# A change to a kernel

A Trainium2 kernel in raw Bass. Each change is traced through the code before it is run; then its result is given, and at the end why.

## The inputs

From the reference program:

~~~python
D_MODEL = 1024
BATCH = 1
SEQ = 512
DEPTH = 1
DEC_BATCH = 8
DEC_SEQ = 1
PAST_LEN = 2048
PAGE_SIZE = 128
N_META = 16
M_HEADS = 4
M_DK = D_MODEL // (2 * M_HEADS)
M_DV = D_MODEL // (2 * M_HEADS)
M_WIDTH = M_HEADS * M_DV
M_CHUNK = 64
A_HD = 64
A_HEADS = D_MODEL // (2 * A_HD)
A_KV_HEADS = 2
A_GROUP = A_HEADS // A_KV_HEADS
A_WIDTH = A_HEADS * A_HD
WINDOW = 128
A_BLOCK = 128
MIX_WIDTH = M_WIDTH + A_WIDTH
REL_BUCKETS = 32
REL_MAX_DIST = 128
N_EXPERTS = 32
TOP_K = 4
D_FF = D_MODEL
SWIGLU_LIMIT = 7.0
SWIGLU_ALPHA = 1.702
MOE_BLOCK = 256
DN_ALPHA = (2.0 * DEPTH) ** 0.25
DN_BETA = (8.0 * DEPTH) ** -0.25
LN_EPS = 1e-5
IN_WIDTHS = (M_HEADS * M_DK, M_HEADS * M_DK, M_WIDTH, M_WIDTH, M_HEADS, M_HEADS,
             A_WIDTH, A_KV_HEADS * A_HD, A_KV_HEADS * A_HD)
N_IN = sum(IN_WIDTHS)
F32 = jnp.float32
kernel_name = 'hymba_mlstm_swa_moe_decode_step'
~~~

The reference program's inputs, by name, type and shape:

~~~text
x_prompt: float32 [1, 512, 1024]
x_sample: float32 [8, 1, 1024]
cache_swa_k: float32 [1, 8, 128, 2, 64]
cache_swa_v: float32 [1, 8, 128, 2, 64]
state_mlstm_C: float32 [1, 8, 4, 128, 128]
state_mlstm_n: float32 [1, 8, 4, 128]
state_mlstm_m: float32 [1, 8, 4]
meta_tokens: float32 [16, 1024]
rel_bias: float32 [32, 8]
w_in: float32 [1, 1024, 2824]
b_igate: float32 [1, 4]
b_fgate: float32 [1, 4]
attn_sinks: float32 [1, 8]
g_mlstm_out: float32 [1, 512]
g_attn_out: float32 [1, 512]
w_out: float32 [1, 1024, 1024]
ln1_g: float32 [1, 1024]
ln1_b: float32 [1, 1024]
w_router: float32 [1, 1024, 32]
b_router: float32 [1, 32]
w_moe1: float32 [1, 32, 1024, 2048]
b_moe1: float32 [1, 32, 2048]
w_moe2: float32 [1, 32, 1024, 1024]
b_moe2: float32 [1, 32, 1024]
ln2_g: float32 [1, 1024]
ln2_b: float32 [1, 1024]
~~~

## The kernel

This version passes the check below. Parts that the changes do not touch are left out, as marked.

~~~python
from contextlib import ExitStack
import numpy as np
import concourse.bass as bass
from concourse import mybir
ALU = mybir.AluOpType
ACT = mybir.ActivationFunctionType
F32 = mybir.dt.float32
I32 = mybir.dt.int32
U32 = mybir.dt.uint32
AX = mybir.AxisListType.X
P = 128
D = 1024
KT = D // P
SEQ, NS, NM = 512, 8, 16
NT = SEQ // P
# ... lines 16 to 21 left out
E, TOPK = 32, 4
GROUPS = (4, 2, 3, 2, 3, 2, 3, 2)
ROUND = len(GROUPS)
# ... lines 25 to 32 left out
AHEAD = E
# ... lines 34 to 44 left out
LISTG = 20
# ... lines 46 to 69 left out
    for tt in range(NT + 1):
# ... lines 71 to 91 left out
UNIT_BANK = [u % BANKS_A if u < EARLY_UNITS else 6 + (u - EARLY_UNITS) % 2 for u in range(len(PLAN))]
# ... lines 93 to 104 left out
        return max(unit_index(kind, c, tt) for tt in range(NT + 1)) + 1
# ... lines 106 to 115 left out
    use = sum(g < len(XBUF[b]) and XBUF[b][g] == XBUF[a % ROUND][g] for b in range(a % ROUND + 1))
    per = XUSE[XBUF[a % ROUND][g]]
    return j * (16 * per) + 16 * (per * (a // ROUND) + use)
PRIME = 2
def scattered_before(j, a, g):
    use = sum(g < GROUPS[i] for i in range(a)) if a >= 0 else -(g < GROUPS[a])
    return j * (16 * YUSE[g]) + 16 * (PRIME + use)
class Chain:
    def __init__(self, eng, sem):
        self.eng, self.sem, self.count, self.base, self.start, self.per_round = eng, sem, {}, {}, {}, {}
    def __call__(self, ins, sem=None, wait=True):
        s = self.sem if sem is None else sem
# ... lines 128 to 143 left out
def decoder_layer(nc, x_prompt, x_sample, cache_k, cache_v, st_C, st_n, st_m, meta, rel_bias, w_in, b_ig, b_fg,
# ... lines 145 to 149 left out
    table = nc.dram_tensor("token_lists", (E, 32, LISTG, 4), F32).ap()
# ... lines 151 to 158 left out
    with ctx:
        def sb(name, n, dt=F32):
            return ctx.enter_context(nc.sbuf_tensor(name, [P, n], dt))
        def sem(name):
            return ctx.enter_context(nc.semaphore(name))
        ring = ctx.enter_context(nc.sbuf_tensor("ring", [P, RING, 2048], F32))
        X = ctx.enter_context(nc.sbuf_tensor("X", [P, NT + 1, D], F32))
# ... lines 166 to 173 left out
        cst = ctx.enter_context(nc.sbuf_tensor("cst", [P, 4, P], F32))
        ident, strict, causal, ones = (cst[:, i, :] for i in range(4))
# ... lines 176 to 238 left out
        keyr, keyg, hot = (vf[0:E, 704 + E * i:704 + E * (i + 1)] for i in range(3))
        keyc0, keyc, rankc = (vf[0:E, 800 + i:801 + i] for i in range(3))
# ... lines 241 to 245 left out
        x1T = vf[:, 1472:2496].rearrange("p (k n) -> p k n", k=KT)
# ... lines 247 to 295 left out
        tokid = sml(5)
        cadd, prime = sml(2), sml(4 * PRIME, 1)
        lists = [sml(2 * n).bitcast(I32).rearrange("p (g c) -> p g c", c=2) for n in GROUPS[0:4]]
        raw = [sml(4 * n).rearrange("p (g w) -> p g w", w=4) for n in GROUPS[0:4]]
        lists, raw = ([v[a % 4][:, 0:GROUPS[a], :] for a in range(ROUND)] for v in (lists, raw))
        cntf = sml(32)
        ovf, cum, key, rank, cap, capq = (sml(32, 1) for _ in range(6))
        tabf = knf[0:1, 1024 + 2 * OVER * E:1024 + 2 * OVER * E + 2 * (AHEAD + OVER)].rearrange("p (c j) -> p c j", c=2)
        tabi = ctx.enter_context(nc.sbuf_tensor("tabi", [1, 2 * (AHEAD + OVER) + 1], I32))
        tab = tabi[:, 0:2 * (AHEAD + OVER)].rearrange("p (c j) -> p c j", c=2)
        n_extra = tabi[0:1, 2 * (AHEAD + OVER):2 * (AHEAD + OVER) + 1]
        PS = ctx.enter_context(nc.psum_tensor("PS", [P, 8, 512], F32))
        def bank(i):
            return PS[:, i, :]
        def heads(b0):
            return PS[:, b0:b0 + 2, :].rearrange("p b (h c) -> p (b h) c", c=256)[:, :, 0:DV + 1]
# ... lines 312 to 315 left out
        unit_mm, unit_act, unit_dve, dve_chain, act_chain = (sem(n) for n in ("unit_mm", "unit_act", "unit_dve", "dve_chain", "act_chain"))
# ... lines 317 to 325 left out
        ln_pow, x1_done, x1_mm, x1_cp = (sem(n) for n in ("ln_pow", "x1_done", "x1_mm", "x1_cp"))
        lg_mm, lg_done, iota_done, top_done = (sem(n) for n in ("lg_mm", "lg_done", "iota_done", "top_done"))
        gexp_done, sel_ready, rank_mm, order_ready, extra_ready = (sem(n) for n in ("gexp_done", "sel_ready", "rank_mm", "order_ready", "extra_ready"))
        place_ready, table_set, table_out, idx_ready = (sem(n) for n in ("place_ready", "table_set", "table_out", "idx_ready"))
        count_mm, order_hot, order_mm = (sem(n) for n in ("count_mm", "order_hot", "order_mm"))
        list_in = [sem("list_in0"), sem("list_in1")]
# ... lines 332 to 338 left out
        s_abc, s_scaled, gt_ready = sem("s_abc"), sem("s_scaled"), sem("gt_ready")
# ... lines 340 to 346 left out
        def landed_w2(j, a, c):
            return j * 8 * ROUND + (BEFORE[W2[a % 2][c]] + 16 * (a // 2 + 1))
        @block.sync
        def _(sp):
            for tt in range(NT):
                sp.dma_start(X[:, tt, :], xp[:, tt, :]).then_inc(x_in[tt], 16)
            sp.wait_ge(zeroed, 1)
            sp.dma_start(X[0:NS, NT, :], x_sample.rearrange("b o d -> (b o) d")).then_inc(x_in[NT], 16)
            sp.dma_start(X[META:SM, NT, :], meta).then_inc(x_in[NT], 16)
            for s, (kind, col) in enumerate(CHUNKS):
# ... lines 357 to 360 left out
                else:
                    first = 2 * (s - 7)
                    for m in range(2):
                        for kv in range(2):
                            a = col + HD * (first + m + G * kv)
# ... lines 366 to 371 left out
            def load_chunk(e, c, s):
                if c < 8:
                    sp.dma_start(slot(s), w1[0, bass.ds(e, 1), P * c:P * c + P, :].rearrange(
                        "e p n -> p (e n)")).then_inc(slot_in[s], 16)
                else:
                    d = c - 8
                    sp.dma_start(rowpair(s), w2[0, bass.ds(e, 1), 2 * P * d:2 * P * d + 2 * P, :].rearrange(
                        "e (p k) n -> p (e k) n", k=2)).then_inc(slot_in[s], 16)
            def load_bias(e):
                sp.dma_start(b1q[0:P:32, :], b1[0, bass.ds(e, 1), :].rearrange("e (t n) -> t (e n)", t=4)).then_inc(b1_in, 16)
# ... lines 382 to 389 left out
            for c in range(6, 12):
                load_chunk(0, c, (W1 + W2[0])[c])
            load_bias(0)
            sp.wait_ge(op_mm, 1 + 2 * NT)
            for c in range(2, 6):
# ... lines 395 to 404 stand in the diff
            load_list(0, 0, 0)
            sp.wait_ge(order_ready, 1)
            load_list(expert_at(1), 1, 1)
            def first_used(j, a, k):
                b = a % ROUND
                if k == 7:
                    sp.wait_ge(l1_mm, first_group(j, a + 1))
                elif k >= EARLY[b]:
                    sp.wait_ge(chunk_used, j * (10 * ROUND) + (10 * a + k + 1))
                else:
                    sp.wait_ge(chunk_used, j * (10 * ROUND) + (10 * a - 2 + k))
                sp.sem_inc(steps, 1)
            def second_used(j, a, c):
                if c == 3:
                    sp.wait_ge(l2_mm, first_group(j, a + 1))
                else:
                    sp.wait_ge(chunk_used, j * (10 * ROUND) + (10 * a + 8 + EARLY[(a + 1) % ROUND] + c))
                sp.sem_inc(steps, 1)
            def expert_loads(j, a):
                n = j * ROUND + a
                left = E - 1 - n if isinstance(n, int) else ROUND
                if left >= 1:
                    e1 = expert_at(n + 1)
                    for k in range(EARLY[a], 8):
                        first_used(j, a, k)
                        load_chunk(e1, k, W1[k])
                        if k == EARLY[a]:
# ... lines 432 to 437 left out
                            if left >= 3:
                                sp.wait_ge(y_done, first_group(j, a) + 2)
                                sp.sem_inc(steps, 1)
                                load_list(expert_at(n + 3), (a + 3) % ROUND, a + 3)
                if left >= 2:
                    e2 = expert_at(n + 2)
                    for k in range(EARLY[(a + 1) % ROUND]):
# ... lines 445 to 458 left out
            for a in range(ROUND):
                expert_loads(0, a)
            with sp.Fori(1, ROUNDS - 1) as j:
                for a in range(ROUND):
                    expert_loads(j, a)
            for a in range(ROUND):
# ... lines 465 to 467 left out
            with sp.Fori(0, OVER) as q:
                with sp.If(q < n_over):
                    sp.wait_ge(y_done, q * 4 + (PER * ROUNDS + 2))
                    sp.sem_inc(steps, 1)
                    sp.wait_ge(idx_ready, q + AHEAD)
                    sp.sem_inc(steps, 1)
                    e = expert_at(q + AHEAD)
                    load_list(e, 0, 0, sp.value_load(tab[0:1, 1, bass.ds(q + AHEAD, 1)], min_val=0, max_val=LISTG - 4))
# ... lines 476 to 482 left out
            for b in range(4):
                sp.wait_ge(y_out[b], n_over * 16 + 16 * (ROUNDS * YUSE[b] + PRIME))
# ... lines 485 to 504 left out
        def _(pool):
# ... lines 506 to 508 left out
            for i in range(4 * PRIME):
                dma(prime[0:1, i:i + 1], consts[0:1, 0:1]).then_inc(y_out[i % 4], 16)
            pool.wait_ge(zeroed, 3)
            dma(table.rearrange("e i g w -> i e (g w)"),
                blank.rearrange("p g w -> p (g w)").unsqueeze(1).to_broadcast([32, E, 4 * LISTG])).then_inc(table_set, 16)
            dma(rel_c, rel_consts).then_inc(rel_in, 16)
            dma(relt, rel_bias).then_inc(rel_in, 16)
            with nc.allow_non_contiguous_dma(reason="a few small columns"):
# ... lines 517 to 521 left out
                dma(sinkb, bass.AP(sinks.tensor, 0, [[0, P], [1, HA]])).then_inc(gb_in, 16)
                for kv in range(2):
                    for b in range(NS):
                        r0 = 32 * kv + G * b
                        dma(sks[r0:r0 + G, 0:1], bass.AP(sinks.tensor, G * kv, [[1, G], [1, 1]])).then_inc(gb_in, 16)
# ... lines 527 to 536 left out
            dma(band_dram, bass.AP(relx.tensor, relx.offset + P - 1, [list(relx.ap[0]), [-1, P], [1, 2 * P]])).then_inc(relw_out, 16)
# ... lines 538 to 556 left out
            for b in range(NS):
                Cb = Cst[:, H * b:H * b + H, :]
                nc.gpsimd.tensor_tensor(Cb, Cb, abc[:, b, :].unsqueeze(2).to_broadcast([P, H, DV]),
# ... lines 560 to 563 left out
            dma(br, bass.AP(b_router.tensor, 0, [[0, P], [1, E]])).then_inc(router_in, 16)
# ... lines 565 to 571 left out
            dma(lng, bass.AP(ln1_g.tensor, 0, [[0, P], [1, D]])).then_inc(ln_in, 16)
            dma(lnb, bass.AP(ln1_b.tensor, 0, [[0, P], [1, D]])).then_inc(ln_in, 16)
            link(nc.gpsimd.memset(powc, -0.5), wait=False)
            nc.gpsimd.iota(iota, [[1, E]], base=0, channel_multiplier=0, allow_small_or_imprecise_dtypes=True)
            nc.gpsimd.iota(tokid, [[P, NT + 1]], base=0, channel_multiplier=1,
# ... lines 577 to 589 left out
            def keep_rows(i):
# ... lines 591 to 593 left out
                dma(x1_dram[P * tt:P * tt + r, :], X[0:r, tt, :]).then_inc(x1_out, 16)
            def list_tokens(i):
                tt = TILES[i]
                r = NS if small(tt) else P
                pool.wait_ge(place_ready, i + 1)
# ... lines 599 to 612 left out
            dma(lng, bass.AP(ln2_g.tensor, 0, [[0, P], [1, D]])).then_inc(ln_in, 16)
            dma(lnb, bass.AP(ln2_b.tensor, 0, [[0, P], [1, D]])).then_inc(ln_in, 16)
# ... lines 615 to 662 left out
        def _(act):
            link = Chain(act, act_chain)
            def empty(kind, a, b):
# ... lines 666 to 670 left out
                src = bank(UNIT_BANK[u])
# ... lines 672 to 792 left out
            def weighted(group, a, g, free):
                act.wait_ge(l2_mm, group + (g + 1))
                act.wait_ge(y_out[g], free)
                nc.scalar.mul(ysb[g], bank(BANK0[a] + g)[:, 0:256], raw[a][:, g, 2:3]).then_inc(y_done, 1)
# ... lines 797 to 810 left out
            for tt in range(NT + 1):
                r = NS if small(tt) else P
                act.wait_ge(y_ready, tt + 1)
                act.dma_start(y_dram[P * tt:P * tt + r, :], X[0:r, tt, :]).then_inc(y_set, 16)
# ... lines 815 to 833 left out
        def _(pe):
            mm, tr = nc.tensor.matmul, nc.tensor.transpose
# ... lines 836 to 839 left out
            def unit(kind, a, b):
# ... lines 841 to 893 left out
                elif kind == "kaT":
                    if a == 0:
                        emptied_unit("kv", 0, NT)
                    for t in range(NT) if a == 0 else [NT]:
                        o = P * t if a == 0 else 0
                        ins = tr(dst[:, o:o + rows_of(t)], kva[0:rows_of(t), t, 0:P], ident[0:rows_of(t), 0:rows_of(t)])
                elif kind == "qs":
                    for h in range(H):
                        ins = tr(dst[0:NS, P * h:P * h + P], qmT[:, h, SEQ:SEQ + NS], ident)
                elif kind == "st":
                    for n in range(NT):
                        ins = mm(dst[:, P * n:P * n + P], kmT[:, a, P * n:P * n + P], qmT[:, a, P * n:P * n + P],
                                 start=True, stop=True)
                elif kind == "am":
                    pe.wait_ge(s_sel, 1)
                    ins = mm(dst[:, 0:NS * H], ones[0:NS, :], Asel.rearrange("p b h -> p (b h)"), start=True, stop=True)
                elif kind == "sk":
# ... lines 911 to 913 left out
                    for b4 in range(4):
                        ins = tr(dst[:, P * b4:P * b4 + P], cK[:, 4 * a + b4, :], ident)
                elif kind == "ss":
# ... lines 917 to 919 left out
                    for b8 in range(NS):
                        ins = mm(dst[:, G * b8:G * b8 + G], KTs[HD * a:HD * a + HD, b8, :],
                                 qaS[HD * a:HD * a + HD, :, b8], start=True, stop=True)
                elif kind == "sc":
                    emptied_unit("ss", 0, 0)
                    emptied_unit("ss", 1, 0)
                    ins = tr(dst[0:64, 0:P], STs, ident)
                elif kind == "sp":
                    pe.wait_ge(s_pn, 1)
                    ins = tr(dst[:, 0:64], SEx, ident[0:64, 0:64])
                elif kind == "so":
                    emptied_unit("sp", 0, 0)
                    pe.wait_ge(cv_in, 16)
                    for kv in range(2):
                        for b8 in range(NS):
                            o = 32 * kv + G * b8
                            ins = mm(dst[0:HD, o:o + G], cV[:, b8, HD * kv:HD * kv + HD], PTs[:, o:o + G], start=True, stop=True)
                elif kind == "nt":
                    pe.wait_ge(s_num, NS)
                    for h in range(H):
                        ins = tr(dst[0:NS, DV * h:DV * h + DV], NUMS[:, :, h], ident)
                elif kind == "sot":
                    emptied_unit("so", 0, 0)
                    for h in range(HA):
                        o = 32 * (h // G) + h % G
                        ins = tr(dst[0:NS, HD * h:HD * h + HD], OTs[:, o:o + 29:G], ident[0:HD, 0:HD])
                ins.then_inc(unit_mm, 1)
            def units_until(first, *key):
                last = unit_index(*key)
                for kind, a, b, who in PLAN[first:last + 1]:
# ... lines 950 to 954 left out
            mm(bank(7)[0:HA, 0:RELW], relt, rel_c[:, 0:RELW], start=True, stop=True).then_inc(rel_mm, 1)
# ... lines 956 to 960 left out
            def new_state(n, k_rows, wv):
                pe.wait_ge(wv_ready, n)
                for h in range(H):
                    ins = mm(heads(4)[:, h, :], k_rows[:, DV * h:DV * h + DV], wv[:, h, :], start=True, stop=True)
                ins.then_inc(state_mm, 1)
            def prompt_chunk(n):
# ... lines 967 to 970 left out
                for h in range(H):
                    mm(heads(0)[:, h, :], qmT[:, h, P * n:P * n + P], CT[:, h, :], start=True, stop=True)
                for h in range(H):
                    ins = mm(heads(2)[:, h, :], Pm[:, h, n, :], vaug[:, n, :].rearrange("p (h c) -> p h c", h=H)[:, h, :],
# ... lines 975 to 977 left out
            def sample_outer(b):
                pe.wait_ge(chunk_read, b // 2 + 1)
                pe.wait_ge(s_vm, b + 1)
                for h in range(H):
                    mm(bank(b % 2)[:, DV * h:DV * h + DV], vms[b % 2][:, DV * h:DV * h + DV], kn[0:NS, NT, DV * h:DV * h + DV],
                       start=True, stop=True)
                mm(bank(2 + b % 2), ident[0:NS, b:b + 1].to_broadcast([NS, P]), qs, start=True, stop=True).then_inc(s_outer, 1)
# ... lines 985 to 1006 left out
            for h in range(H):
                tr(bank(0)[:, DV * h:DV * h + DV], CT[:, h, 0:DV], ident)
            tr(bank(1)[0:H, 0:P], CT[:, :, DV], ident).then_inc(fin_mm, 1)
# ... lines 1010 to 1014 left out
            def scores(i):
# ... lines 1016 to 1018 left out
                for h in range(4 * half, 4 * half + 4):
# ... lines 1020 to 1022 left out
                    if n == 0:
                        mm(dst[:, 0:SM], q, kaT[pr, SEQ:COLS], start=True, stop=True)
                        ins = mm(dst[:, P:2 * P], q, kaT[pr, 0:P], start=True, stop=True)
                    else:
                        ins = mm(dst, q, kaT[pr, P * (n - 1):P * (n + 1)], start=True, stop=True)
                ins.then_inc(at_mm, 1)
            def turn_weights(i):
# ... lines 1030 to 1033 left out
                for h in range(4 * half, 4 * half + 4):
                    for kb in range(2):
                        m = 2 * h + kb
                        w = SM if n == 0 and kb == 0 else P
                        ins = tr(bank(4 + m // 4)[0:w, P * (m % 4):P * (m % 4) + P], Ssb[:, h, P * kb:P * kb + w], ident)
                ins.then_inc(at_tr, 1)
            def weighted_values(i):
# ... lines 1041 to 1043 left out
                for h in range(4 * half, 4 * half + 4):
# ... lines 1045 to 1047 left out
                    mm(dst, PTa[0:k0, 2 * h, :], prev, start=True, stop=False)
                    ins = mm(dst, PTa[:, 2 * h + 1, :], kva[:, n, v], start=False, stop=True)
# ... lines 1050 to 1060 left out
            def turn_rows(i):
# ... lines 1062 to 1068 left out
                for k in range(KT):
                    ins = tr(bank(k // 4)[:, P * (k % 4):P * (k % 4) + r], mix[0:r, tt, P * k:P * k + P], ident[0:r, 0:r])
                ins.then_inc(mt_mm, 1)
            def project(i, half):
# ... lines 1073 to 1077 left out
                if small(TILES[i]):
                    for k in range(KT):
                        if k % 2 == 0:
                            pe.wait_ge(slot_in[(s0 + k // 2) % STREAM], streamed(s0 + k // 2))
                        for t in range(4):
                            ins = mm(bank(2)[32 * t:32 * t + NS, 0:256], mixT[i % 2][:, k, 0:NS],
                                     rowpair((s0 + k // 2) % STREAM)[:, k % 2, 256 * t:256 * t + 256],
                                     start=(k == 0), stop=(k == KT - 1))
                else:
                    for k in range(KT):
                        ins = mm(bank(2 + 2 * (i % 2) + half), mixT[i % 2][:, k, :],
                                 rowpair((s0 + k // 2) % STREAM)[:, k % 2, 512 * half:512 * half + 512],
                                 start=(k == 0), stop=(k == KT - 1))
                ins.then_inc(op_mm, 1)
            def turn_x1(i):
# ... lines 1093 to 1117 stand in the diff
                mm(bank(7)[0:r, 0:E], strict[:, 0:r], SEL[:, i, :], start=(i == 0), stop=True).then_inc(rank_mm, 1)
            turn_rows(0)
            project(0, 0)
# ... lines 1121 to 1132 stand in the diff
            logits(NT)
# ... lines 1134 to 1146 stand in the diff
                r = NS if small(tt) else P
                if tt >= 2:
                    pe.wait_ge(y_ready, tt - 1)
                for half in range(2):
                    ins = mm(bank(4 * (tt % 2) + half)[0:r, :], GTT[:, P * tt:P * tt + r], b2sb[:, 512 * half:512 * half + 512],
                             start=True, stop=True)
                ins.then_inc(b2_mm, 1)
            def turn_tokens(count, a, landed):
                pe.wait_ge(idx_ready, count + 1)
                for g in range(GROUPS[a]):
                    i = XBUF[a][g]
                    pe.wait_ge(xg_in[i], landed[g])
                    for u in range(2):
                        o = 256 * (g % 2) + P * u
                        ins = tr(bank(6 + g // 2)[:, o:o + P], xg[i][:, P * u:P * u + P], ident)
                    if g % 2 == 1 or g == GROUPS[a] - 1:
                        ins.then_inc(xt_mm, 1)
            def first_product(a, k, s, arrived):
                pe.wait_ge(slot_in[s], arrived)
                for g in range(GROUPS[a]):
                    for t in range(4):
                        ins = mm(bank(BANK0[a] + g)[32 * t:32 * t + 32, :],
# ... lines 1169 to 1174 left out
            def turn_activations(group, g):
# ... lines 1176 to 1178 left out
                for u in range(2):
                    ins = tr(bank(6 + g % 2)[:, P * u:P * u + P], lt[g % 2][:, u::2], ident)
                ins.then_inc(turn_mm, 1)
            def second_product(a, group, g, slots, arrived):
                pe.wait_ge(turn_ready, group + (g + 1))
                for f in range(KT):
                    if g == 0 and f % 2 == 0:
                        pe.wait_ge(slot_in[slots[f // 2]], arrived[f // 2])
                    for t in range(4):
                        ins = mm(bank(BANK0[a] + g)[32 * t:32 * t + 32, 0:256],
# ... lines 1189 to 1193 left out
            def expert(j, a):
                n, group, nxt = j * ROUND + a, first_group(j, a), (a + 1) % ROUND
                last = isinstance(n, int) and n == E - 1
                def ahead(k):
# ... lines 1198 to 1206 left out
                ahead(0)
                turn_activations(group, 0)
                ahead(1)
                turn_activations(group, 1)
                for g in range(GROUPS[a]):
                    second_product(a, group, g, W2[a % 2], [landed_w2(j, a, c) for c in range(4)])
                    if g + 2 < GROUPS[a]:
                        ahead(g + 2)
# ... lines 1215 to 1220 left out
            with pe.Fori(0, ROUNDS - 1) as j:
                for a in range(ROUND):
                    expert(j, a)
            for a in range(ROUND):
                expert(ROUNDS - 1, a)
            n_over = pe.value_load(n_extra, min_val=0, max_val=OVER)
            with pe.Fori(0, OVER) as q:
                with pe.If(q < n_over):
                    group = q * 4 + PER * ROUNDS
                    turn_tokens(q + AHEAD, 0, [q * 16 + 16 * (ROUNDS * XUSE[g] + 1) for g in range(4)])
# ... lines 1231 to 1240 left out
            pe.wait_ge(idx_ready, n_over + AHEAD)
# ... lines 1242 to 1244 left out
        def _(dve):
            V = nc.vector
            link = Chain(dve, dve_chain)
            V.memset(X[0:64, NT, :], 0.0).then_inc(zeroed, 1)
# ... lines 1249 to 1258 left out
            def empty(kind, a, b):
                u = unit_index(kind, a, b)
                dve.wait_ge(unit_mm, u + 1)
                src = bank(UNIT_BANK[u])
                if kind == "x":
                    r = rows_of(a)
                    ins = V.tensor_copy(xT[:, 4 * b:4 * b + 4, cols_of(a)],
                                        src.rearrange("p (k n) -> p k n", n=P)[:, :, 0:r])
                elif kind == "kv":
                    ins = V.tensor_copy(kva[0:rows_of(b), b, :], src[0:rows_of(b), 0:CH])
                elif kind == "v":
                    r = rows_of(b)
                    h0 = 2 * (a - 1)
                    ins = V.tensor_copy(vh[0:r, b, h0:h0 + 2, 0:DV], src[0:r, 0:CH].rearrange("p (h c) -> p h c", h=2))
                elif kind == "g":
                    cs = slice(HALF * b, HALF * b + HALF)
                    link(V.tensor_scalar(ra[:, cs], src[0:4, 0:HALF], big_b[0:4, :], None, ALU.add))
                    ins = V.tensor_scalar(rb[:, cs], src[32:36, 0:HALF], bf_b[32:36, :], None, ALU.add)
                elif kind == "k":
                    ins = V.tensor_scalar(kmT[:, a - K0, HALF:COLS], src[:, 0:HALF], float(DV) ** -0.5, None, ALU.mult)
                elif kind == "q":
                    ins = V.tensor_copy(qmT[:, a - Q0, HALF:COLS], src[:, 0:HALF])
                elif kind == "a":
                    link(V.tensor_copy(qaT[:, a - A0, HALF:SEQ], src[:, 0:SEQ - HALF]))
                    ins = V.tensor_copy(qaS[:, a - A0, :], src[:, SEQ - HALF:SEQ - HALF + NS])
                elif kind == "gc":
                    g = src[:, 0:68 * (NT + 1)].rearrange("p (t c) -> p t c", c=68)
                    link(V.tensor_copy(GC[:, 0:NT, :], g[:, 0:NT, :]))
                    ins = V.tensor_copy(GC[0:SM, NT, :], g[0:SM, NT, :])
                elif kind == "ms":
                    ins = V.tensor_copy(Me[:, 0, :], src[:, SM - 1:SM * H:SM])
                elif kind == "mb":
                    link(V.tensor_copy(Me[:, 1:NT + 1, a], src[:, P - 1:SEQ:P]))
                    ins = V.tensor_tensor(Pm[:, a], causal.unsqueeze(1).to_broadcast([P, NT, P]),
                                          src.rearrange("p (n t) -> p n t", n=NT), ALU.subtract)
                elif kind == "kns":
                    dve.wait_ge(relw_out, 16)
                    ins = V.tensor_copy(kn[0:SM, NT, :], src[0:SM, :])
                elif kind == "kaT":
                    ins = V.tensor_copy(kaT[:, SEQ:COLS], src[:, 0:SM])
                elif kind == "qs":
                    ins = V.tensor_copy(qs, src[0:NS, :])
                elif kind == "st":
                    dve.wait_ge(exp_intra, a + 1)
                    ins = V.tensor_tensor(Pm[:, a], Pm[:, a], src.rearrange("p (n t) -> p n t", n=NT), ALU.mult)
                elif kind == "am":
                    ins = V.tensor_copy(abc.rearrange("p b h -> p (b h)"), src[:, 0:NS * H])
                elif kind == "ss":
                    ins = V.tensor_scalar(STs[:, 32 * a:32 * a + 32], src[:, 0:32], HD ** -0.5, None, ALU.mult)
                elif kind == "sc":
                    dve.wait_ge(bs_in, 16 * 2 * NS)
                    ins = V.tensor_tensor(SEx, src[0:64, 0:P], bSs, ALU.add)
                elif kind == "sp":
                    ins = V.tensor_copy(PTs, src[:, 0:64])
                elif kind == "so":
                    ins = V.tensor_copy(OTs, src[0:HD, 0:64])
                elif kind == "nt":
                    ins = V.tensor_tensor(msr, msr, h8(src[0:NS, :]), ALU.mult)
                elif kind == "sot":
                    dve.wait_ge(ns_done, 16)
                    ins = V.tensor_copy(mix[0:NS, NT, 512:1024], src[0:NS, :])
                ins.then_inc(unit_dve, 1)
                dve.wait_ge(unit_dve, emptied(u + 1, "dve"))
            def empty_until(first, *key):
                last = unit_index(*key)
                for kind, a, b, who in PLAN[first:last + 1]:
# ... lines 1325 to 1329 left out
            def cols4(ap, r0=0, r1=P, n=DV + 1):
                return ap.unsqueeze(2).to_broadcast([r1 - r0, H, n])
# ... lines 1332 to 1348 left out
            for dst, data, op in ((rc, rb, ALU.add), (ra, rb, ALU.max)):
                for cs, n, init in ((pmeta, NM, 0.0), (pprompt, SEQ, dst[:, COLS - 1:COLS])):
                    link(V.tensor_tensor_scan(dst[:, cs], one.to_broadcast([4, n]), data[:, cs], init, ALU.mult, op))
                if dst is rc:
                    for cs in (pmeta, pprompt):
                        link(V.tensor_tensor(rb[:, cs], ra[:, cs], rc[:, cs], ALU.subtract))
            for cs in (pmeta, pprompt):
# ... lines 1356 to 1358 left out
                link(ins) if cs is pmeta else link(ins, gate_rows)
# ... lines 1360 to 1373 left out
            link(V.tensor_tensor(Asel, ident[0:NS, 0:NS].unsqueeze(2).to_broadcast([NS, NS, H]),
                                 sa.unsqueeze(1).to_broadcast([NS, NS, H]), ALU.mult), s_sel)
# ... lines 1376 to 1388 left out
            def own_value(b):
                link(V.tensor_scalar(h8(vms[b % 2]), vh[0:NS, NT, :, 0:DV], ident[0:NS, b:b + 1], None, ALU.mult), s_vm)
# ... lines 1391 to 1455 left out
            S4 = PS[:, 0:4, :].rearrange("p b (h k) -> p (b h) k", h=2)
# ... lines 1457 to 1480 left out
            def attended(i):
                n, half = i // 2, i % 2
                dve.wait_ge(at_pv, i + 1)
                link(V.tensor_tensor(mix[:, n, 512 + 256 * half:768 + 256 * half].rearrange("p (h c) -> p h c", h=4),
                                     bank(4 + 2 * half)[:, 0:256].rearrange("p (h c) -> p h c", h=4),
                                     den4[:, 4 * half:4 * half + 4].unsqueeze(2).to_broadcast([P, 4, HD]), ALU.mult), at_out)
# ... lines 1487 to 1493 left out
            def turned_rows(i):
                r = NS if small(TILES[i]) else P
                dve.wait_ge(mt_mm, i + 1)
                link(V.tensor_tensor(mixT[i % 2][:, :, 0:r], PS[:, 0:2, :].rearrange("p b (k n) -> p (b k) n", n=P)[:, :, 0:r],
                                     gcol.unsqueeze(2).to_broadcast([P, KT, r]), ALU.mult), mt_cp)
# ... lines 1499 to 1501 left out
            link(V.tensor_scalar(vals[:, :, :, 0], tokid.unsqueeze(2).to_broadcast([P, NT + 1, TOPK]), 4.0, None, ALU.mult))
# ... lines 1503 to 1505 left out
            link(V.tensor_scalar(keyc0, tokid[0:E, 0:1], -1.0, None, ALU.mult))
            link(V.tensor_scalar(keyc0[0:1], keyc0[0:1], 1e5, None, ALU.add))
            def residual_half(i, half):
                tt = TILES[i]
                z = X[:, tt, 512 * half:512 * half + 512]
# ... lines 1511 to 1513 left out
            def residual_small():
                z = X[0:NS, NT, :]
# ... lines 1516 to 1522 left out
            def normalise(i):
                tt = TILES[i]
                r = NS if small(tt) else P
                z = X[0:r, tt, :]
                if i == 0:
                    dve.wait_ge(ln_in, 32)
                link(V.tensor_scalar(nbias[0:r], bag[0:r, 0:1], -1.0, None, ALU.mult))
                link(V.scalar_tensor_tensor(z, z, nbias[0:r], lng[0:r, :], ALU.add, ALU.mult))
                dve.wait_ge(ln_pow, i + 1)
# ... lines 1532 to 1539 stand in the diff
                if i == 0:
                    dve.wait_ge(router_in, 32)
                dve.wait_ge(lg_mm, i + 1)
                link(V.tensor_tensor(LG[0:r, tt, :], bank(6)[0:r, 0:E], br[0:r, :], ALU.add), lg_done)
                link(V.max(top8[0:r, tt, :], LG[0:r, tt, :]))
# ... lines 1545 to 1547 left out
                link(V.tensor_tensor(OH[i % 2][0:r], iota[0:r, :].unsqueeze(1).to_broadcast([r, TOPK, E]),
                                     idxf[0:r, tt, :].unsqueeze(2).to_broadcast([r, TOPK, E]), ALU.is_equal))
# ... lines 1550 to 1554 left out
            def give_places(i):
                tt = TILES[i]
                r = NS if small(tt) else P
                dve.wait_ge(gexp_done, i + 1)
                link(V.reciprocal(gsum[0:r, tt:tt + 1], gsum[0:r, tt:tt + 1]))
                link(V.tensor_tensor(vals[0:r, tt, :, 2], gat[0:r, tt, :], gsum[0:r, tt:tt + 1].to_broadcast([r, TOPK]), ALU.mult))
                dve.wait_ge(rank_mm, i + 1)
                link(V.tensor_tensor(OR[0:r], OH[i % 2][0:r], bank(7)[0:r, 0:E].unsqueeze(1).to_broadcast([r, TOPK, E]), ALU.mult))
                link(V.tensor_reduce(r4[0:r], OR[0:r], AX, ALU.add))
                link(V.tensor_scalar(g4[0:r], r4[0:r], -15.5, 1.0 / 32, ALU.add, ALU.mult))
                link(V.tensor_scalar(g4[0:r], g4[0:r], MAGIC, None, ALU.add))
                link(V.tensor_scalar(g4[0:r], g4[0:r], -MAGIC, 1.0 - 32.0 * LISTG, ALU.add, ALU.mult))
                link(V.scalar_tensor_tensor(r4[0:r], r4[0:r], float(LISTG), g4[0:r], ALU.mult, ALU.add))
                link(V.scalar_tensor_tensor(place[0:r, tt, :], idxf[0:r, tt, :], 32.0 * LISTG, r4[0:r], ALU.mult, ALU.add), place_ready)
            def gates_by_expert(i, done=None):
                tt = TILES[i]
                r = NS if small(tt) else P
                link(V.tensor_tensor(OG[0:r], OH[i % 2][0:r], vals[0:r, tt, :, 2].unsqueeze(2).to_broadcast([r, TOPK, E]), ALU.mult))
                link(V.tensor_reduce(GT_[0:r, tt, :], OG[0:r].rearrange("p k e -> p e k"), AX, ALU.add), done)
            turned_rows(0)
            turned_rows(1)
            residual_small()
            centre(0)
# ... lines 1578 to 1591 stand in the diff
            give_places(NT - 1)
# ... lines 1593 to 1598 stand in the diff
            link(V.tensor_scalar(keyg, keyr, keyc, None, ALU.is_gt))
            link(V.tensor_reduce(rankc, keyg, AX, ALU.add))
            link(V.tensor_scalar(hot, iota[0:E, :], rankc, None, ALU.is_equal), order_hot)
            cnt = cntf[0:1, :]
            link(V.tensor_copy(cnt, bank(2)[0:1, 0:E]))
            link(V.memset(tab, 0))
            ids = iota[0:1, 0:E]
            order = tab[:, 0, 0:E].rearrange("p (i h o) -> p i h o", h=4, o=2)
            dve.wait_ge(order_mm, 2)
# ... lines 1608 to 1614 stand in the diff
            def read_list(a, m, landed, placed):
                dve.wait_ge(list_in[m % 2], landed)
                for g in range(GROUPS[a]):
                    dve.wait_ge(y_out[g], placed[g])
# ... lines 1619 to 1632 stand in the diff
            link(V.scalar_tensor_tensor(cap, cap, 64.0, capq, ALU.add, ALU.add))
            link(V.tensor_tensor(cum, cnt, cap, ALU.subtract))
            c4 = cmpo[:, 0:4, :].rearrange("p q e -> p (q e)").rearrange("p (e b) -> p e b", b=4)
            link(V.tensor_tensor(c4, cum.unsqueeze(2).to_broadcast([1, E, 4]),
                                 times128.unsqueeze(1).to_broadcast([1, E, 4]), ALU.is_gt))
            link(V.tensor_reduce(ovf, c4, AX, ALU.add))
            link(V.tensor_tensor_scan(cum, ones[0:1, 0:1].to_broadcast([1, E]), ovf, 0.0, ALU.mult, ALU.add))
            link(V.tensor_tensor(cmpq, cum.unsqueeze(1).to_broadcast([1, OVER, E]),
                                 iota[0:1, 0:OVER].unsqueeze(2).to_broadcast([1, OVER, E]), ALU.is_le))
            link(V.tensor_tensor(cmpo, cmpq, ovf.unsqueeze(1).to_broadcast([1, OVER, E]), ALU.mult))
            to, tb = tabf[:, 0, AHEAD:AHEAD + OVER], tabf[:, 1, AHEAD:AHEAD + OVER]
# ... lines 1644 to 1647 left out
            link(V.tensor_tensor(cmpq, to.unsqueeze(2).to_broadcast([1, OVER, E]), ids.unsqueeze(1).to_broadcast([1, OVER, E]),
                                 ALU.is_equal))
            link(V.tensor_tensor(cmpq, cmpq, cap.unsqueeze(1).to_broadcast([1, OVER, E]), ALU.mult))
# ... lines 1651 to 1655 left out
            link(V.tensor_copy(tab[:, :, AHEAD:AHEAD + OVER], tabf[:, :, AHEAD:AHEAD + OVER]))
# ... lines 1657 to 1666 left out
                    dve.wait_ge(turn_mm, group + (g - 1))
                link(V.tensor_scalar(lt[g % 2], ht[:, 1::2], LIMIT, -LIMIT, ALU.min, ALU.max))
                link(V.scalar_tensor_tensor(lt[g % 2], lt[g % 2], 1.0, gt, ALU.add, ALU.mult))
                dve.wait_ge(sig_ready, group + (g + 1))
                link(V.tensor_tensor(lt[g % 2], lt[g % 2], sg, ALU.mult), a_ready)
# ... lines 1672 to 1678 stand in the diff
                    activations(group, a, g)
            link.loop([(dve_chain, 3 * PER), (idx_ready, ROUND), (b1_shuf, ROUND), (g_ready, PER), (a_ready, PER)])
            with dve.Fori(0, ROUNDS - 1) as j:
                link.start_round(j)
                for a in range(ROUND):
# ... lines 1684 to 1686 left out
            link.end_loop(ROUNDS - 1)
            for a in range(ROUND):
                expert(ROUNDS - 1, a)
            link.loop([(dve_chain, 12), (idx_ready, 1), (b1_shuf, 1), (g_ready, 4), (a_ready, 4)])
            n_over = dve.value_load(n_extra, min_val=0, max_val=OVER)
# ... lines 1692 to 1698 stand in the diff
                        activations(q * 4 + PER * ROUNDS, 0, g)
                    link.end_round()
                    dve.sem_inc(steps, 1)
            link = Chain(dve, f_chain)
# ... lines 1703 to 1758 left out
~~~

## The check

Each version is built for the chip and then run in the instruction-level simulator with its race detector on. The run must end, and the outputs must be finite and agree with the reference within bounds. A version can fail by a data race, a semaphore race, a deadlock, NaN or inf, wrong values, a read of memory that it has not written, or a refusal by the build. The simulator fills memory that was never written with NaN and refuses most reads of bytes that still belong to an earlier tile. The race detector takes semaphore waits and drains, with what follows from them, as order. Queue order serves between TensorE's matmuls and transposes, except in the row-tile case below; on another engine it does not order a compute instruction's write after an earlier compute instruction's read, whatever the distance. It also counts as data races, when nothing orders them, two engines on one PSUM bank and 32-partition quadrant, reads included; two matmuls from different row tiles of one tiling mode into one bank and quadrant; and two Pool instructions in which different Q7 cores both read or both write the same 16 partitions, the cores being counted from each operand's start partition. A wait on an engine's compute instruction covers its earlier compute instructions. Most reads of SBUF or PSUM bytes last written under another tensor's name are refused, padding included.

## Change 1, to the kernel above

~~~diff
--- before.py
+++ after.py
@@ -395,10 +395,9 @@
                 load_chunk(0, c, W1[c])
             def load_list(e, a, m, first=None):
                 n = GROUPS[a]
-                for c in range(4):
-                    src = table[bass.ds(e, 1), :, 0:n, :] if first is None else table[bass.ds(e, 1), :, bass.ds(first, n), :]
-                    sp.dma_start(raw[a][32 * c:32 * c + 32].rearrange("p g w -> p (g w)"),
-                                 src.rearrange("e i g w -> (e i) (g w)")).then_inc(list_in[m % 2], 16)
+                src = table[bass.ds(e, 1), :, 0:n, :] if first is None else table[bass.ds(e, 1), :, bass.ds(first, n), :]
+                sp.dma_start(raw[a].rearrange("p g w -> p (g w)"),
+                             src.rearrange("e i g w -> e i (g w)").to_broadcast([4, 32, 4 * n])).then_inc(list_in[m % 2], 16)
             def expert_at(count):
                 return sp.value_load(tab[0:1, 0, bass.ds(count, 1)], min_val=0, max_val=E - 1)
             sp.wait_ge(table_out, 16 * TOPK * (NT + 1))
@@ -1093,25 +1092,26 @@
                 tt = TILES[i]
                 r = NS if small(tt) else P
                 pe.wait_ge(x1_done, i + 1)
-                if i:
+                if 0 < i < NT:
                     pe.wait_ge(lg_done, i)
-                if i >= 2:
-                    pe.wait_ge(place_ready, i - 1)
+                    pe.wait_ge(place_ready, i)
                 for k in range(KT):
-                    ins = tr(bank(6 + k // 4)[:, P * (k % 4):P * (k % 4) + r], X[0:r, tt, P * k:P * k + P], ident[0:r, 0:r])
+                    ins = tr(bank((6 if i < NT else 0) + k // 4)[:, P * (k % 4):P * (k % 4) + r], X[0:r, tt, P * k:P * k + P], ident[0:r, 0:r])
                 ins.then_inc(x1_mm, 1)
             def logits(i):
                 r = NS if small(TILES[i]) else P
                 pe.wait_ge(x1_cp, i + 1)
                 if i == 0:
                     pe.wait_ge(router_in, 32)
+                if i == NT:
+                    pe.wait_ge(lg_done, NT)
                 for k in range(KT):
                     ins = mm(bank(6)[0:r, 0:E], x1T[:, k, 0:r], wr[:, k, :], start=(k == 0), stop=(k == KT - 1))
                 ins.then_inc(lg_mm, 1)
             def rank_tokens(i):
                 r = NS if small(TILES[i]) else P
                 pe.wait_ge(sel_ready, i + 1)
-                pe.wait_ge(x1_cp, min(i + 2, NT + 1))
+                pe.wait_ge(x1_cp, i + 1)
                 if i:
                     pe.wait_ge(place_ready, i)
                     mm(bank(7)[0:r, 0:E], ones[:, 0:r], SUM[:, i - 1, :], start=True, stop=False)
@@ -1121,12 +1121,12 @@
             turn_rows(1)
             for i in range(1, NT + 1):
                 project(i, 0)
+                if i >= 2:
+                    rank_tokens(i - 2)
                 project(i, 1)
                 if i < NT:
                     turn_rows(i + 1)
                 turn_x1(i - 1)
-                if i >= 2:
-                    rank_tokens(i - 2)
                 logits(i - 1)
             turn_x1(NT)
             rank_tokens(NT - 1)
@@ -1134,13 +1134,13 @@
             rank_tokens(NT)
             mm(bank(2)[0:E, 0:E], ones[:, 0:E], SUM[:, NT, :], start=True, stop=True)
             mm(bank(2)[0:E, E:E + 1], SUM[:, NT, :], ones[:, 0:1], start=True, stop=True).then_inc(count_mm, 1)
-            pe.wait_ge(order_hot, 1)
-            mm(bank(3)[0:1, 0:E], tokid[0:E, 0:1], hot, start=True, stop=True).then_inc(order_mm, 1)
-            mm(bank(3)[0:1, E:2 * E], rankc, ident[0:E, 0:E], start=True, stop=True).then_inc(order_mm, 1)
             pe.wait_ge(gt_ready, 1)
             for tt in range(NT + 1):
                 ins = tr(bank(4 + tt // 4)[0:E, P * (tt % 4):P * (tt % 4) + P], GT_[:, tt, :], ident)
             ins.then_inc(gt_mm, 1)
+            pe.wait_ge(order_hot, 1)
+            mm(bank(3)[0:1, 0:E], tokid[0:E, 0:1], hot, start=True, stop=True).then_inc(order_mm, 1)
+            mm(bank(3)[0:1, E:2 * E], rankc, ident[0:E, 0:E], start=True, stop=True).then_inc(order_mm, 1)
             pe.wait_ge(gt_cp, 1)
             pe.wait_ge(b2_in, 16)
             for tt in range(NT + 1):
@@ -1532,8 +1532,9 @@
                 link(V.scalar_tensor_tensor(z, z, rstd[0:r], lnb[0:r, :], ALU.mult, ALU.add), x1_done)
             def turned_x1(i):
                 r = NS if small(TILES[i]) else P
+                b0 = 6 if i < NT else 0
                 dve.wait_ge(x1_mm, i + 1)
-                link(V.tensor_copy(x1T[:, :, 0:r], PS[:, 6:8, :].rearrange("p b (k n) -> p (b k) n", n=P)[:, :, 0:r]), x1_cp)
+                link(V.tensor_copy(x1T[:, :, 0:r], PS[:, b0:b0 + 2, :].rearrange("p b (k n) -> p (b k) n", n=P)[:, :, 0:r]), x1_cp)
             def choose(i):
                 tt = TILES[i]
                 r = NS if small(tt) else P
@@ -1578,14 +1579,14 @@
             normalise(0)
             for i in range(1, NT + 1):
                 residual_half(i, 0)
+                if i >= 2:
+                    give_places(i - 2)
+                    gates_by_expert(i - 2)
                 residual_half(i, 1)
                 centre(i)
                 if i < NT:
                     turned_rows(i + 1)
                 turned_x1(i - 1)
-                if i >= 2:
-                    give_places(i - 2)
-                    gates_by_expert(i - 2)
                 normalise(i)
                 choose(i - 1)
             turned_x1(NT)
@@ -1593,6 +1594,7 @@
             choose(NT)
             gates_by_expert(NT - 1)
             give_places(NT)
+            gates_by_expert(NT, gt_ready)
             dve.wait_ge(count_mm, 1)
             link(V.scalar_tensor_tensor(keyr, bank(2)[0:E, 0:E], float(E), keyr0, ALU.mult, ALU.add))
             link(V.scalar_tensor_tensor(keyc, bank(2)[0:E, E:E + 1], float(E), keyc0, ALU.mult, ALU.add))
@@ -1608,7 +1610,6 @@
             link(V.tensor_copy(order[:, :, :, 0], bank(3)[0:1, 0:16].rearrange("p (h i) -> p i h", h=4)))
             link(V.tensor_copy(order[:, :, :, 1], bank(3)[0:1, 16:32].rearrange("p (i h) -> p i h", h=4)), order_ready)
             link(V.tensor_copy(rank, bank(3)[0:1, E:2 * E]))
-            gates_by_expert(NT, gt_ready)
             dve.wait_ge(gt_mm, 1)
             link(V.tensor_copy(GTT[:, 0:SEQ], bank(4)[0:E, :]))
             link(V.tensor_copy(GTT[:, SEQ:NTOK], bank(5)[0:E, 0:NS]), gt_cp)
@@ -1619,14 +1620,15 @@
                 dve.sem_inc(steps, 1)
                 link(V.tensor_tensor(lists[a], raw[a][:, :, 0:2], cadd.unsqueeze(1).to_broadcast([P, GROUPS[a], 2]), ALU.add),
                      idx_ready)
-            read_list(0, 0, 64, [16 * PRIME] * 4)
             dve.wait_ge(x1_out, 16 * (NT + 1))
             for tt in range(NT + 1):
+                if tt == 2:
+                    read_list(0, 0, 16, [16 * PRIME] * 4)
                 r, b0 = NS if small(tt) else P, 4 * (tt % 2)
                 dve.wait_ge(b2_mm, tt + 1)
                 link(V.scalar_tensor_tensor(X[0:r, tt, :], X[0:r, tt, :], ALPHA, PS[0:r, b0:b0 + 2, :].rearrange("p b n -> p (b n)"),
                                             ALU.mult, ALU.add), y_ready)
-            read_list(1, 1, 64, [16 * PRIME] * 4)
+            read_list(1, 1, 16, [16 * PRIME] * 4)
             link(V.tensor_scalar(times128, iota[0:1, 0:4], float(P), None, ALU.mult))
             link(V.tensor_scalar(cap, rank, 16.0, 32.0, ALU.is_lt, ALU.mult))
             link(V.tensor_scalar(capq, rank, 4.0, 32.0, ALU.is_lt, ALU.mult))
@@ -1672,7 +1674,7 @@
             def expert(j, a):
                 n, group, ahead = j * ROUND + a, first_group(j, a), (a + 2) % ROUND
                 if not (isinstance(n, int) and n + 2 >= E):
-                    read_list(ahead, a, j * 32 * ROUND + 64 * (1 + (a + 2) // 2),
+                    read_list(ahead, a, j * 8 * ROUND + 16 * (1 + (a + 2) // 2),
                               [scattered_before(j, a - 1, g) for g in range(GROUPS[ahead])])
                 spread_bias(n)
                 for g in range(GROUPS[a]):
@@ -1692,7 +1694,7 @@
             with dve.Fori(0, OVER) as q:
                 with dve.If(q < n_over):
                     link.start_round(q)
-                    read_list(0, 0, q * 64 + 64 * (AHEAD // 2 + 1),
+                    read_list(0, 0, q * 16 + 16 * (AHEAD // 2 + 1),
                               [q * 16 + 16 * (ROUNDS * YUSE[g] + PRIME) for g in range(4)])
                     spread_bias(q + E)
                     for g in range(4):
~~~

### Trace

1. Hunks in order.
- `load_list`: four 32-partition DMAs become one 128-partition DMA from a source broadcast to `[4, 32, 4 * n]`; `list_in` rises 16 per list.
- `turn_x1`, `logits`, `rank_tokens`: waits on `lg_done`, `place_ready`, `x1_cp` change; for i = NT the transposes go to banks 0 and 1.
- PE loop: `rank_tokens(i - 2)` moves between `project(i, 0)` and `project(i, 1)`.
- PE tail: the `GT_` transposes (banks 4, 5) go before the `order_hot` products (bank 3).
- `turned_x1`: reads `b0` = 6, or 0 for i = NT.
- DVE loop: `give_places` and `gates_by_expert` of i-2 move between the residual halves.
- DVE tail: `gates_by_expert(NT, gt_ready)` moves before `count_mm`.
- `read_list(0, ...)` moves into the y loop at tt = 2; thresholds 64 become 16, in four places.

2. The load. Take n = 4. The source is `[1, 32, 4, 4]`, rearranged to `[1, 32, 16]`; g steps 4 and w steps 1, so (g w) merges. Broadcasting the size-1 dim gives `[4, 32, 16]`, 2048 elements. The destination is `[128, 16]`, also 2048, and in row-major order partition 32c + i receives row i for every c, which is what the four DMAs wrote. A source may repeat under the DMA rules in the Trainium skill; the destination names each element once and steps partitions only in dim 0. The two operands have different ranks (2 and 3). Would the builder insist on equal shapes? The Trainium skill does not say, and no printed DMA settles it. This remains a risk. The slowest dims 128 and 4 give k = 4 engines; the semaphore still reaches 16.

3. `list_in` counts. List m raises `list_in[m % 2]` by 16. Lists 0 and 1 give 16 each, matching `read_list(0, 0, 16, ...)` and `read_list(1, 1, 16, ...)`. For n = 0 the read is of list 2: `16 * (1 + 2 // 2)` = 32, the second even list. For j = 1, a = 3 the list is 13, the seventh odd one: 64 + 16 * (1 + 2) = 112 = 7 * 16. For n = 29 (j = 3, a = 5), list 31: 192 + 16 * 4 = 256 = 16 * 16. Overflow q = 0: 16 * 17 = 272, the seventeenth even list. All agree.

4. Could two lists in flight fill one count? List n+3 is issued after `y_done` of `first_group(j, a) + 2`. It shares its semaphore with list n+1, whose read, for n >= 1, stands on DVE at expert n-1, ahead of the activations that lead to that `y_done`. So the earlier wait is already met. The lines for list 2 are left out.

5. PE order, NT = 4. TILES[0] is the small tile, since `residual_small()` precedes `centre(0)`.
- i = 1: project(1,0), project(1,1), turn_rows(2), turn_x1(0), logits(0).
- i = 2: project(2,0), rank(0), project(2,1), turn_rows(3), turn_x1(1), logits(1).
- i = 4: project(4,0), rank(2), project(4,1), turn_x1(3), logits(3).
- Then turn_x1(4), rank(3), logits(4), rank(4).

6. Bank 7. rank(0) overwrites turn_x1(0)'s data: its wait `x1_cp` >= 1 covers the copy. turn_x1(1) overwrites rank(0), which `give_places(0)` reads: `place_ready` >= 1 closes it. turn_x1(3) waits for 3, covering rank(2). rank(3) follows turn_x1(3)'s data with `x1_cp` >= 4; turn_x1(4) no longer touches bank 7, so the dropped `i + 2` is not missed. rank(4) waits `place_ready` >= 4, so `give_places(3)` has read.

7. Bank 6. turn_x1(i) waits `lg_done` >= i for i = 1 to 3. logits(i) waits `x1_cp` >= i + 1. logits(4) overwrites logits(3), read by `choose(3)`; with turn_x1(4) gone elsewhere, its wait `x1_cp` >= 5, raised by `turned_x1(4)` after `choose(3)` on DVE, covers that read, and `pe.wait_ge(lg_done, NT)` only repeats it.

8. Banks 0 and 1. turn_x1(4) overwrites turn_rows(4). Its reader `turned_rows(4)` runs on DVE at i = 3; turn_x1(4) waits `x1_done` >= 5, raised by normalise(4) later on DVE, and a wait covers the engine's earlier instructions. residual_half(4) reads banks 2 and 3, not these. The next writer is the b2 product at tt = 0, which follows `gt_cp`, raised by DVE long after `turned_x1(4)`. TensorE writes complete in issue order, and all these operands start at row 0, so no differing row tiles appear.

9. `x1T`: can `turned_x1(4)` overwrite it while logits(3) reads? It waits `x1_mm` >= 5, from turn_x1(4), which PE issues after logits(3). TensorE matmuls complete in program order, so this closes.

10. Deadlock, trip i = 4. DVE: residual_half(4,0) needs project(4,0); give_places(2) needs rank(2), which PE issues next; rank(2) needs `sel_ready` 3 from choose(2), at the end of DVE's trip 3, which needs logits(2) on PE's trip 3. Then turn_x1(3) needs `place_ready` 3 and `x1_done` 4, both earlier on DVE. Tail: DVE turned_x1(4), give_places(3), choose(4) against PE turn_x1(4), rank(3), logits(4) match in order. ACT's and Pool's own loops are left out, so whether `gexp_done` 3 comes before anything of centre(4) cannot be read; those waits are only asked for earlier than before within the same trip.

11. Scratch. `OH[i % 2]`: gates(i-2) uses it before choose(i-1) writes the other half; at the end choose(4) writes OH[0] after gates(2), and gates(3) uses OH[1]. `gates_by_expert(NT, gt_ready)` follows give_places(4), which writes `vals[..., 2]`, so its input is ready. `OG` already ran after `keyr0` and `keyc0` were made. Whether `OR` or `OG` shares bytes with half 0's statistics, or `GT_` with `keyr`, lies in left-out lines.

12. Tail order. PE raises `count_mm`, waits `gt_ready`, transposes, then waits `order_hot`. DVE raises `gt_ready` before waiting `count_mm`, then raises `order_hot`, then waits `order_mm` 2. No cycle. PE writes banks 4 and 5 while DVE reads bank 2: different banks. Banks 4 and 5 last held the residual of i = 3, read before `x1_done` 4.

13. `read_list(0)` at tt = 2. DVE has raised `y_ready` 2 by then; PE's b2 at tt = 2 and 3 needs only 1 and 2, and at tt = 4 needs 3. The list needs `table_out`, hence Pool's work on `place_ready`, all already raised, and `y_out` at the primed 32. `idx_ready` 1 still precedes 2, and it now follows the `x1_out` wait, which only strengthens it. Every consumer of `idx_ready` comes later; PE's turn_tokens stands after its b2 loop. This holds.

14. Weighing. No printed line shows a failure. The riskiest new access is turn_x1(4) into banks 0 and 1, closed by `pe.wait_ge(x1_done, i + 1)` with turned_rows(4) earlier on DVE; bank 6 is closed by the `x1_cp` wait of logits(4). What remains is the builder's view of a 2-D destination against a 3-D broadcast source, and the left-out aliases. The forecast is a pass.

Verdict before the run: it passes the check (chance of passing: 80 in 100).

### Result

The version passed the check. It also gave the right result on a Trainium2 chip.

## Why change 1 passed

A near version failed with a data race:

~~~text
PsumBankConflict: PSUM bank conflict (core 0): PE WRITE(PS) and the earlier DVE READ(PS) both use PSUM bank 7, partitions 0-31, and nothing orders them: the earlier instruction is DVE instruction #302 and engine PE is only synchronized with DVE instructions through #297.
Prior Instruction I-11035 : DVE TensorTensor wait:S[rank_mm]>=1 out=[dt.float32@vaug_set+1088:[[2580, 8], [1, 128]]] in=[dt.float32@vaug_set+832:[[2580, 8], [1, 128]], dt.float32@PS_set+3584:[[4096, 8], [0, 4], [1, 32]]] op=AluOpType.mult  update:S[dve_chain]++1
[cut]
~~~

From that version to this one:

~~~diff
--- before.py
+++ after.py
@@ -1095,6 +1095,5 @@
                 if 0 < i < NT:
                     pe.wait_ge(lg_done, i)
-                    if i > 1:
-                        pe.wait_ge(place_ready, i)
+                    pe.wait_ge(place_ready, i)
                 for k in range(KT):
                     ins = tr(bank((6 if i < NT else 0) + k // 4)[:, P * (k % 4):P * (k % 4) + r], X[0:r, tt, P * k:P * k + P], ident[0:r, 0:r])
~~~

The easiest place to break is bank 7 around i = 1. The change issues `rank_tokens(0)` before `turn_x1(1)`; before it, `turn_x1(1)` came first. `rank_tokens(0)` leaves its sums in `bank(7)[0:r, 0:E]`, and `give_places(0)` reads them on DVE. `turn_x1(1)` then writes banks 6 and 7.

Its other waits come too early to cover that read. `x1_done` 2 comes from `normalise(1)` and `lg_done` 1 from `choose(0)`, both in DVE's trip 1, while `give_places(0)` runs in trip 2. Only `pe.wait_ge(place_ready, i)` with i = 1 orders the write after the read.

The near version applied that wait only under `if i > 1:`. Its message names the reader: a DVE multiply waiting on `rank_mm` >= 1, reading 8 partitions of bank 7, which is `give_places(0)`. The PE writer is not named; it is likely `turn_x1(1)`, since `rank_tokens(1)` and the later `turn_x1` calls that write bank 7 wait on `place_ready`.

The wait causes no deadlock because the DVE loop moves as well: `give_places(i - 2)` now precedes `turned_x1(i - 1)`.

The deciding rule, that two engines on one bank and quadrant need an order, is in the message, and the Trainium skill's PSUM page agrees.

The trace in hindsight. Step 6 decided it: "`place_ready` >= 1 closes it" is exactly the wait that the near version lacks at i = 1. Step 10 shows that the wait can be met, tracing trip 4. Step 14 ranked the move to banks 0 and 1 as riskiest, while the near run failed on bank 7.



The pass settles step 2's doubt for this build: the 2-D destination with the 3-D broadcast source was accepted. It also shows that step 11's possible aliases and step 10's ACT and Pool order did no harm in this run. Step 4's remark on list 2, step 10's `sel_ready` and step 13's "Every consumer of `idx_ready` comes later" rested on left-out lines.

To carry over. When a PSUM producer is moved ahead of another writer of the same bank, recount that writer's wait from the first trip, so that it covers the new reader, and check that the reading engine's order lets the wait be met.
